# A change to a kernel

A Trainium2 kernel in raw Bass. Each change is traced through the code before it is run; then its result is given, and at the end why.

## The inputs

From the reference program:

~~~python
D_MODEL = 1024
BATCH = 1
SEQ = 512
DEPTH = 2
N_A_LAYERS = DEPTH // 2
N_B_LAYERS = DEPTH - N_A_LAYERS
CHUNK = 128
GMLP_WIDTH = 2 * D_MODEL
GMLP_GROUPS = 16
GMLP_GROUP_DIM = GMLP_WIDTH // GMLP_GROUPS
N_HEADS = 16
HEAD_DIM = D_MODEL // N_HEADS
Q_BLOCK = 128
FFN_HIDDEN = -(-8 * D_MODEL // (3 * 256)) * 256
EPS = 1e-6
DEPTH_2 = 1
D_PLE = 256
M_HEADS = 4
M_QK = 128
M_V = 256
M_WIDTH = M_HEADS * M_V
M_CHUNK = 64
CONV_W = 4
A_HEADS = 8
A_DH = 64
A_WIDTH = A_HEADS * A_DH
IDX_HEADS = 8
IDX_DH = 64
TOPK_MAX = 256
REL_BUCKETS = 32
REL_MAX_DIST = 128
D_MIX = M_WIDTH + A_WIDTH
PROJ_SIZES = [
    M_HEADS * M_QK,
    M_HEADS * M_QK,
    M_WIDTH,
    M_WIDTH,
    M_WIDTH,
    2 * M_HEADS,
    A_WIDTH,
    A_WIDTH,
    A_WIDTH,
    A_WIDTH,
    IDX_HEADS * IDX_DH,
    IDX_DH,
    IDX_HEADS,
]
PROJ_TOTAL = int(sum(PROJ_SIZES))
SPLIT_POINTS = [int(v) for v in np.cumsum(PROJ_SIZES)[:-1]]
_drawn_inputs = setup_inputs
def setup_inputs(seed=0):
    out = dict(first_inputs(seed))
    for name, value in second_inputs(seed + 1).items():
        if name != "x":
            out[name + "_2"] = value
    return out
def setup_inputs(seed=0):
    import zlib
    import numpy as np
    out = dict(_drawn_inputs(seed))
    spreads = {}
    factors = {'pre_mix_g': 2.991,
     'post_ffn_g': 2.735,
     'a_b_in': 8.0,
     'a_ln_g': 8.0,
     'a_ln_b': 48.082,
     'kv_ada_b': 7.92,
     'kv_norm_g': 3.852,
     'k_norm_g': 8.0,
     'b_q_norm_g': 6.575,
     'rel_bias_2': 3.218,
     'm_norm_2': 3.551}
    for name, (base, spread) in spreads.items():
        noise = np.random.default_rng([zlib.crc32(name.encode()), seed]).standard_normal(out[name].shape)
        drawn = base * np.exp(spread * noise) if base else spread * noise
        out[name] = __import__('jax').numpy.asarray(drawn.astype(out[name].dtype))
    for name, factor in factors.items():
        out[name] = (out[name] * factor).astype(out[name].dtype)
    return out
~~~

## The kernel

This version passes the check below. Parts that the changes do not touch are left out, as marked.

~~~python
from contextlib import ExitStack
import numpy as np
import concourse.bass as bass
from concourse import mybir
from concourse.alu_op_type import AluOpType as ALU
F32 = mybir.dt.float32
F32R = mybir.dt.float32r
ACT = mybir.ActivationFunctionType
ds = bass.ds
P = 128
T = 512
NB = T // P
D = 1024
DC = D // P
GW = 2 * D
GC = GW // P
F = 2816
FC = F // P
NH, DH = 16, 64
MH, MQK, MV = 4, 128, 256
AH = 8
# ... lines 22 to 27 left out
COLS = 256
KU = 4
RING = 4
REL_BUCKETS, REL_MAX_DIST = 32, 128
ADA_PE = 4
UROW = 640
# ... lines 34 to 67 left out
        s.unit0, s.group0, s.read0 = unit, group, count[s.reader]
# ... lines 69 to 73 left out
def build_program(nc, io):
    S = number_stages()
    ctx = ExitStack()
    with ctx:
        def sem(name):
            return ctx.enter_context(nc.semaphore(name))
        base = 16512
        cursor = [base]
        def place(name, shape, dt=F32, at=None):
            size = int(np.prod(shape[1:])) * 4
            if at is None:
                at = cursor[0]
                cursor[0] += (size + 31) // 32 * 32
            return nc.alloc_sbuf_tensor_at(name, shape, dt, offset=at)
        K = 1024
# ... lines 89 to 94 left out
        hh = place("hh", [P, DC, T], F32R)
        hl = place("hl", [P, DC, T], F32R)
# ... lines 97 to 100 left out
        ones = place("ones", [P, P])
# ... lines 102 to 106 left out
        scol = place("scol", [P, 8])
        bcol = place("bcol", [P, 8])
        c_act = place("c_act", [P, 8])
# ... lines 110 to 115 stand in the diff
        m_stat = place("m_stat", [P, 5, MH, NB], at=stat_at)
        moments = place("moments", [P, NB, 2])
# ... lines 118 to 123 stand in the diff
        mt = place("mt", [P, 2, NB, MH])
        kvbf = place("kvbf", [16, 1])
        bgate = place("bgate", [MH, 2])
# ... lines 127 to 133 left out
        ph = cursor[0]
# ... lines 135 to 138 left out
        y_hi = place("y_hi", [P, GC, T], F32R, at=ph)
        y_lo = place("y_lo", [P, GC, T], F32R, at=h_at)
        v = place("v", [P, NB, GW], at=ph + 32 * K)
        ada_first = place("ada_first", [P, ADA_PE, DC, COLS], at=ph)
# ... lines 143 to 148 left out
        rows = place("rows", [P, 3, P], at=ph + 80 * K)
        act_hi = place("act_hi", [P, FC, T], F32R, at=ph)
        act_lo = place("act_lo", [P, FC, T], F32R, at=ph + 44 * K)
# ... lines 152 to 164 left out
        wf_lo = place("wf_lo", [P, DC, P], F32R, at=ph + 98 * K)
        wf_hi = place("wf_hi", [P, DC, P], F32R, at=ph + 94 * K)
        og_hi = place("og_hi", [P, DC, T], F32R, at=ph)
        og_lo = place("og_lo", [P, DC, T], F32R, at=ph + 16 * K)
# ... lines 169 to 210 left out
        aux = ctx.enter_context(nc.psum_tensor("aux", [P, 2, T], F32))
        landed = [sem(f"w_landed{s}") for s in range(RING)]
        w_split_hi = sem("w_split_hi")
        w_split = sem("w_split")
        w_used = sem("w_used")
        acc_done = sem("acc_done")
        acc_read = {"act": sem("acc_read_act"), "dve": sem("acc_read_dve")}
        ada_first_in = [sem(f"ada_first_in{s}") for s in range(ADA_PE)]
        ada_landed = [sem("ada_landed0"), sem("ada_landed1")]
        par_in, x_landed, ws_in, b_in_in, q_bias_in, gates_in = (sem(n) for n in (
            "par_in", "x_landed", "ws_in", "b_in_in", "q_bias_in", "gates_in"))
        wf_in, fox_nd_out, xw_in, one_hot_in, rel_u_out, p_landed = (sem(n) for n in (
            "wf_in", "fox_nd_out", "xw_in", "one_hot_in", "rel_u_out", "p_landed"))
        stored, consts, par_t, par_ok, c_ok, xt_ps = (sem(n) for n in (
            "stored", "consts", "par_t", "par_ok", "c_ok", "xt_ps"))
        x_ready, ada_used, ada_ready, ada_sum, ada_col, sq_ready = (sem(n) for n in (
            "x_ready", "ada_used", "ada_ready", "ada_sum", "ada_col", "sq_ready"))
        sq_summed, rs_ready, std_ready, t_ready, h_hi, h_ready = (sem(n) for n in (
            "sq_summed", "rs_ready", "std_ready", "t_ready", "h_hi", "h_ready"))
        sg_ready, a_hi, act_ready, ws_masked, wst_ps, wst_ready = (sem(n) for n in (
            "sg_ready", "a_hi", "act_ready", "ws_masked", "wst_ps", "wst_ready"))
        v_added, v_gelu, ln_moments, ln_std, v_norm, r_ps = (sem(n) for n in (
            "v_added", "v_gelu", "ln_moments", "ln_std", "v_norm", "r_ps"))
        r_read, mix_ps, mix_read, hsq_ready, hs_ps, hstd = (sem(n) for n in (
            "r_read", "mix_ps", "mix_read", "hsq_ready", "hs_ps", "hstd"))
        kq_ready, wf_zero, wf_split_hi, wf_split, f_ps, f_read = (sem(n) for n in (
            "kq_ready", "wf_zero", "wf_split_hi", "wf_split", "f_ps", "f_read"))
        ls_abs, ls_log, fox_d_ready, og_ps, xw_zero, xw_split_hi = (sem(n) for n in (
            "ls_abs", "ls_log", "fox_d_ready", "og_ps", "xw_zero", "xw_split_hi"))
        xw_split, xw_ps, xw_read, ix_ps, ix_relu, ix_added = (sem(n) for n in (
            "xw_split", "xw_ps", "xw_read", "ix_ps", "ix_relu", "ix_added"))
        ix_done, xpad_zero, xpad_ready, conv_ready, conv_used, u_ps = (sem(n) for n in (
            "ix_done", "xpad_zero", "xpad_ready", "conv_ready", "conv_used", "u_ps"))
        row_u_ready, dmask_ready, mz_ready, ogate_ready, fg_ready, em_ready = (sem(n) for n in (
            "row_u_ready", "dmask_ready", "mz_ready", "ogate_ready", "fg_ready", "em_ready"))
        mt_ps, mt_ready, m_staged, gb_ps, gb_ready, qk_ps = (sem(n) for n in (
# ... lines 247 to 254 stand in the diff
                a[n] = sem(f"{kind}_{n}")
        fx.update(q=q_fox, k=k_fox, v=v_fox, pairs=NH // 2, toeplitz=False)
        dx.update(q=aq, k=ak, v=av, pairs=AH // 2, toeplitz=True)
        block = ctx.enter_context(nc.Block())
        def times(eng, n, body, unroll=False):
# ... lines 260 to 270 left out
        def load_unit(sp, st, src, i, j, x):
            n, s, (k0, nk) = unit_no(st, i, j, x), slot_of(st, i, j, x), st.units[j][x]
            sp.wait_ge(w_used, n + 1)
            for dst, ap in src(i, j, k0, nk, raw[:, s, 0:nk, :]):
                sp.dma_start(dst, ap).then_inc(landed[s], 16)
        def columns(w, c0, step):
            def src(i, j, k0, nk, dst):
# ... lines 278 to 281 left out
        def gu_src(w):
            wv = w.rearrange("(k p) (a f) -> p k a f", p=P, a=2)
            def src(i, j, k0, nk, dst):
# ... lines 285 to 318 left out
        ada_w, kv_ada_w = io["ada_w"], io["kv_ada_w"]
        def ada_load(sp, w, c0, step):
            n = step - ADA_PE
            for half in range(2):
                sp.wait_ge(ada_used, 2 * n + half + 1)
                sp.dma_start(ada_raw[:, half], w[half * 512:half * 512 + 512, ds(c0, COLS)].rearrange("(k p) n -> p k n", p=P)) \
                    .then_inc(ada_landed[half], 16)
# ... lines 326 to 329 left out
        def load_stage(sp, name, ada=None, unroll=False, skip=0):
# ... lines 331 to 341 left out
            if unroll or st.iters - first <= 1 or st.per_body % RING:
                for i in range(first, st.iters):
                    body(i)
            else:
# ... lines 346 to 351 stand in the diff
            return acc[:, b // 2, b % 2, :]
        WIDTH = [P * (b + 1) for b in range(NB)]
        OFF = [sum(WIDTH[:b]) for b in range(NB)]
        TW = [P * (NB - s) for s in range(NB)]
        TOFF = [sum(TW[:s]) for s in range(NB)]
        T_BANKS = [(aux[:, 0, :], (0,)), (aux[:, 1, :], (1, 3)), (ada_ps, (2,))]
# ... lines 358 to 370 left out
        def attention_pool(pool, a):
            pool.nop().then_inc(a["mb_ready"], 2)
            def body(i):
                for e in range(2):
# ... lines 375 to 377 left out
                    for b in range(NB):
                        lo = (NB - 1 - b) * P if a["toeplitz"] else 0
                        last = pool.tensor_tensor(a["mb"][:, e, OFF[b]:OFF[b] + WIDTH[b]], a["rb"][:, e, lo:lo + WIDTH[b]],
# ... lines 381 to 471 left out
        def attention_dve(dve, a, ending=None):
# ... lines 473 to 476 left out
            def soft(h, e):
                dve.wait_ge(a["mb_ready"], h + 3)
                dve.wait_ge(a["t_ps"], 3 * h + 3)
                for b in range(NB):
# ... lines 481 to 483 left out
                    dve.tensor_tensor_reduce(a["p"][:, e, part], bank(b)[:, 0:WIDTH[b]], a["mb"][:, e, part], -1.0, 3e38,
                                             ALU.add, ALU.min, negmax[:, e, b:b + 1]).then_inc(a["lg_ready"], 1)
# ... lines 486 to 512 left out
        def lead(eng, name, split, epilogue, following, unroll=False):
# ... lines 514 to 525 left out
        def split_hi(act, st, i, j):
            for x, (_, nk) in enumerate(st.units[j]):
                s = slot_of(st, i, j, x)
                act.wait_ge(landed[s], landed_value(st, i, j, x))
                act.activation(w_hi[:, s, 0:nk, :], raw[:, s, 0:nk, :], ACT.Copy).then_inc(w_split_hi, 1)
        def split_lo(pool, st, i, j):
            for x, (_, nk) in enumerate(st.units[j]):
                s = slot_of(st, i, j, x)
                pool.wait_ge(w_split_hi, unit_no(st, i, j, x) + 1)
                pool.tensor_tensor(w_lo[:, s, 0:nk, :], raw[:, s, 0:nk, :], w_hi[:, s, 0:nk, :].bitcast(F32),
                                   ALU.subtract).then_inc(w_split, 1)
        def wait_sums(eng, st, i, j):
            eng.wait_ge(w_used, done(st, i, j))
        def sums(j):
            return acc[:, j]
        def sums_tok(j):
# ... lines 542 to 568 stand in the diff
            sp.dma_start(b_in[:], io["a_b_in"][0:1, GW:2 * GW].broadcast_to([P, GW])).then_inc(b_in_in, 16)
            sp.wait_ge(par_t, 3)
# ... lines 571 to 576 stand in the diff
            par(rel[:], io["rel_bias_2"], gates_in)
            for j in range(2):
                ada_load(sp, ada_w[0], COLS * (8 + j), 8 + j)
            load_stage(sp, "mlp_u", lambda i, j: ada_load(sp, ada_w[0], COLS * (8 + 2 * i + j), 8 + 2 * i + j), skip=2)
            load_stage(sp, "mlp_v", lambda i, j: ada_load(sp, ada_w[0], COLS * (16 + 2 * i + j), 16 + 2 * i + j))
            def two_kv(i, j):
                for a in range(2):
                    ada_load(sp, kv_ada_w, COLS * (4 * i + 2 * j + a), 24 + 4 * i + 2 * j + a)
            load_stage(sp, "mlp_out", two_kv)
            load_stage(sp, "gu0", lambda i, j: ada_load(sp, ada_w[1], COLS * (2 * i + j), 32 + 2 * i + j))
            load_stage(sp, "down0", lambda i, j: ada_load(sp, ada_w[1], COLS * (22 + j), 54 + j) if i == 0 else None, unroll=True)
            load_stage(sp, "k")
            sp.wait_ge(wf_zero, 1)
            sp.dma_start(wf_raw[:, :, 0:NH], io["kv_w"][:, 2 * D:2 * D + NH].rearrange("(k p) n -> p k n", p=P)).then_inc(wf_in, 16)
# ... lines 591 to 593 left out
            sp.dma_start(io["fox_nd"], gl_f[:, 4, :]).then_inc(fox_nd_out, 16)
# ... lines 595 to 605 left out
            sp.dma_start(one_hot[:], io["one_hot"]).then_inc(one_hot_in, 16)
# ... lines 607 to 609 left out
            sp.dma_start(io["rel_u"], row_u[:].unsqueeze(1).broadcast_to([AH, P, UROW])).then_inc(rel_u_out, 16)
# ... lines 611 to 615 left out
            attention_sp(sp, dx, lambda h: bass.AP(io["rel_u"].tensor, h * P * UROW + P - 1, [[UROW - 1, P], [1, T]]))
            load_stage(sp, "mix_out", skip=1)
            sp.wait_ge(dx["lg_ready"], 4 * AH + 8)
            sp.dma_start(p_in[:], io["p_2"][0, 0].rearrange("(b p) d -> p b d", p=P)).then_inc(p_landed, 16)
            load_stage(sp, "ple")
            sp.wait_ge(out_ready, NB)
            sp.dma_start(io["out"][0].rearrange("(b p) d -> p b d", p=P), x_out[:]).then_inc(stored, 16)
            sp.wait_ge(stored, 16)
# ... lines 624 to 642 stand in the diff
            act.wait_ge(par_ok, 3)
            act.activation(c_act[:], par_b[:, 104:112], ACT.Silu).then_inc(c_ok, 1)
            squares_of_x(0, 0)
            deviation(0)
            split_hi(act, S["mlp_u"], 0, 0)
            hi_chunks("h0", DC, hh)
# ... lines 649 to 662 left out
            act.activation(small[:, 0:NB], moments[:, :, 1], ACT.Sqrt, bias=eps[:]).then_inc(ln_std, 1)
            act.wait_ge(ln_ready, 1)
            for b in range(NB // 2, NB):
                act.activation(v[:, b, :], v[:, b, :], ACT.Identity, bias=ln_shift[:, b:b + 1], scale=small[:, 4 + b:5 + b]).then_inc(v_norm_act, 1)
# ... lines 667 to 689 left out
            def head_norm_epilogue(dst, c0):
                def epi(st, i, j):
# ... lines 692 to 695 left out
                    for m in range(2):
                        act.activation(sq[:, m, :], sums(j)[:, m, :], ACT.Square).then_inc(hsq_ready, 1)
                    t = 4 * i + 2 * j
                    act.activation(dst[:, t:t + 2, :], sums(j), ACT.Copy).then_inc(acc_read["act"], 1)
# ... lines 700 to 704 left out
            def head_deviation(c):
                for m in range(2):
# ... lines 707 to 709 left out
                    act.activation(tmp[:, m, :], aux[:, m, :], ACT.Sqrt, bias=eps[:], scale=1.0 / DH).then_inc(hstd, 1)
            lead(act, "k", split_hi, head_norm_epilogue(k_fox, 0), "v", unroll=True)
            act.wait_ge(wf_in, 16)
            act.activation(wf_hi[:], wf_raw[:], ACT.Copy).then_inc(wf_split_hi, 1)
            def tokens_epilogue(dst):
                def epi(st, i, j):
                    wait_sums(act, st, i, j)
                    c = COLS * (2 * i + j)
                    act.activation(dst[:, :, c:c + COLS], sums_tok(j), ACT.Copy).then_inc(acc_read["act"], 1)
                return epi
            lead(act, "v", split_hi, tokens_epilogue(v_fox), "q", unroll=True)
            def log_sigmoid(parts, ab, n):
                act.wait_ge(ls_abs, n)
                act.activation(ab, ab, ACT.Exp, scale=-1.0)
# ... lines 724 to 731 stand in the diff
                    wait_sums(act, st, i, j)
                    t = 4 * i + 2 * j
                    act.activation(dst[:, t:t + 2, :], sums(j), func).then_inc(acc_read["act"], 1)
                return epi
            lead(act, "gate", split_hi, func_epilogue(gate, ACT.Sigmoid), "fox_out", unroll=True)
            act.wait_ge(kq_ready, 16)
            attention_act(act, fx)
            hi_chunks("og", DC, og_hi)
            lead(act, "fox_out", split_hi, output_epilogue(5, y_fox), "gu1", unroll=True)
# ... lines 741 to 752 left out
            def scaled_epilogue(dst, scale):
                def epi(st, i, j):
                    wait_sums(act, st, i, j)
                    t = 4 * i + 2 * j
                    act.activation(dst[:, t:t + 2, :], sums(j), ACT.Copy, scale=scale).then_inc(acc_read["act"], 1)
                return epi
            lead(act, "ixq", split_hi, scaled_epilogue(ixq, 64.0 ** -0.5), "mqk", unroll=True)
            for n in range(3 * IH):
# ... lines 761 to 764 left out
                act.activation(tmp[:, n % 4, 0:w], aux[:, n % 2, 0:w], ACT.Relu).then_inc(ix_relu, 1)
            def conv_epilogue(st, i, j):
# ... lines 767 to 774 left out
                for m in range(2):
                    dst = mq[:, t + m, :] if t + m < MH else mk[:, t + m - MH, :]
                    act.wait_ge(conv_ready, t + m + 1)
                    act.activation(dst, tmp[:, 2 + m, :], ACT.Silu).then_inc(conv_used, 1)
            lead(act, "mqk", split_hi, conv_epilogue, "mv", unroll=True)
            lead(act, "mv", split_hi, tokens_epilogue(mv), "aqk", unroll=True)
            def aqk_epilogue(st, i, j):
                wait_sums(act, st, i, j)
                t = 4 * i + 2 * j
                dst = aq[:, t:t + 2, :] if t < 4 else ak[:, t - 4:t - 2, :]
                act.activation(dst, sums(j), ACT.Copy, scale=64.0 ** -0.5 if t < 4 else 1.0).then_inc(acc_read["act"], 1)
# ... lines 786 to 810 left out
            act.wait_ge(w_used, S["mix_out"].unit0 + RING)
# ... lines 812 to 837 left out
            act.activation(m_stat[:, 3], m_stat[:, 2], ACT.Sqrt, bias=eps[:], scale=1.0 / MV).then_inc(hm_std, 1)
            attention_act(act, dx)
            hi_chunks("mix", 12, mix_hi)
            def mix_epilogue(st, i, j):
                for m in range(2):
                    k = 4 * i + 2 * j + m
                    act.wait_ge(acc_read["dve"], st.read0 + 2 * i + j + 1 + 2)
                    act.activation(hh[:, k, :], xT[:, k, :], ACT.Copy).then_inc(h_hi, 1)
            lead(act, "mix_out", split_hi, mix_epilogue, "ple", unroll=True)
            hi_chunks("pt", 2, pt_hi, t0=84)
            def ple_epilogue(st, i, j):
                if j == 0:
                    wait_sums(act, st, i, j)
                    if i == 0:
                        act.wait_ge(h_ready, CH["pt"] + 2)
# ... lines 853 to 857 left out
            for b in range(NB):
                act.wait_ge(ot_ps, b + 1)
                act.activation(x_out[:, b, :].rearrange("p (a n) -> p a n", a=2), acc[:, b % 2], ACT.Copy).then_inc(out_ready, 1)
        @block.gpsimd
        def _(pool):
# ... lines 863 to 882 left out
            def lo_chunks(name, n, hi, lo, src=None):
                for k in range(n):
# ... lines 885 to 887 left out
                    pool.tensor_tensor(lo[:, k, :], x, hi[:, k, :].bitcast(F32), ALU.subtract).then_inc(h_ready, 1)
# ... lines 889 to 900 left out
            pool.nop().then_inc(act_ready, 2)
            def gu_epilogue(st, i, j):
                f = 2 * i + j
                pool.wait_ge(a_hi, (FC if st.name == "gu1" else 0) + f + 1)
                pool.tensor_tensor(act_lo[:, ds(f, 1), :], tmp[:, 2 + j:3 + j, :], act_hi[:, ds(f, 1), :].bitcast(F32),
                                   ALU.subtract).then_inc(act_ready, 1)
# ... lines 907 to 917 left out
            pool.tensor_tensor(wf_lo[:], wf_raw[:], wf_hi[:].bitcast(F32), ALU.subtract).then_inc(wf_split, 1)
# ... lines 919 to 928 left out
            pool.wait_ge(w_used, S["ixq"].unit0 + RING)
# ... lines 930 to 945 left out
            def mix_epilogue(st, i, j):
                for m in range(2):
                    k = 4 * i + 2 * j + m
                    pool.wait_ge(h_hi, CH["xg"] + k + 1)
                    pool.tensor_tensor(hl[:, k, :], xT[:, k, :], hh[:, k, :].bitcast(F32), ALU.subtract).then_inc(h_ready, 1)
# ... lines 951 to 954 left out
        def _(pe):
            pe.nop().then_inc(w_used, RING)
            def products(out, pairs, first, last, check=False):
                for n, (w, x) in enumerate(pairs):
                    ins = pe.matmul(out, w, x, start=first and n == 0, stop=last and n == len(pairs) - 1, skip_group_check=check)
                return ins
            def gemm(name, hi, lo, ready, ready0, after=None, unroll=False, second=None):
                st = S[name]
                before = STAGES[STAGES.index(st) - 1] if st.group0 else None
                def body(i):
                    for j in range(2):
                        pe.wait_ge(acc_read[st.reader], st.read0 + 2 * i + j + 1)
                        if before and before.reader != st.reader:
                            pe.wait_ge(acc_read[before.reader], before.read0 + before.groups + j + 1)
                        a_hi, a_lo, a_ready, a_ready0 = second if second and j else (hi, lo, ready, ready0)
                        kc = st.kchunks[j]
# ... lines 971 to 979 stand in the diff
                                        wh, wl = w_hi[:, s, kk, :], w_lo[:, s, kk, :]
                                        ins = products(sums_tok(j)[:, b, :], ((a_hi[:, k, blk], wh), (a_hi[:, k, blk], wl), (a_lo[:, k, blk], wh)),
                                                       k == 0 and b % 2 == 0, k == kc - 1, True)
                                else:
                                    for m in range(2):
                                        col = slice(m * P, (m + 1) * P)
                                        wh, wl = w_hi[:, s, kk, col], w_lo[:, s, kk, col]
                                        ins = products(sums(j)[:, m, :], ((wh, a_hi[:, k, :]), (wh, a_lo[:, k, :]), (wl, a_hi[:, k, :])),
                                                       k == 0, k == kc - 1)
                            ins.then_inc(w_used, 1)
                        if after:
                            after(i, j)
                times(pe, st.iters, body, unroll or st.per_body % RING != 0)
            def ada_column(step, par, setup=False):
                n = step - ADA_PE
                pe.wait_ge(ada_ready, n + 1)
                if not setup:
                    pe.wait_ge(ada_col, n + 1)
                elif n >= 2:
                    pe.wait_ge(ada_col, n - 1)
                for m in range(2):
                    ins = pe.matmul(ada_ps[:, 2 * par + m:2 * par + m + 1], ada_acc[:, par, m * P:(m + 1) * P], ones[:, 0:1],
# ... lines 1002 to 1028 stand in the diff
                pe.transpose(bank(n)[:, 0:r], rows[0:r, n, :], ident[0:r, 0:r]).then_inc(par_t, 1)
            pe.wait_ge(x_landed, 16)
            pe.wait_ge(par_ok, 3)
            banks = [bank(0), bank(1), bank(2), bank(3), ms, ada_ps, aux[:, 0, :], aux[:, 1, :]]
# ... lines 1033 to 1037 left out
            square_sums(0)
            pe.wait_ge(c_ok, 1)
            for s in range(ADA_PE):
                pe.wait_ge(ada_first_in[s], 16)
# ... lines 1042 to 1045 left out
            ins.then_inc(ada_first_ps, 1)
# ... lines 1047 to 1064 left out
            gemm("mlp_v", hh, hl, h_ready, CH["h0"], lambda i, j: ada_column(16 + 2 * i + j, j))
            pe.wait_ge(v_norm, NB // 2)
            pe.wait_ge(v_norm_act, NB // 2)
            pe.wait_ge(r_read, 4)
            for g in range(16):
                if g >= 2:
                    pe.wait_ge(mix_read, g - 1)
                for b in range(NB):
                    ins = pe.matmul(aux[:, g % 2, b * P:(b + 1) * P], v[:, b, g * P:(g + 1) * P], ws_t[:, g, :], start=True, stop=True)
                ins.then_inc(mix_ps, 1)
# ... lines 1075 to 1088 stand in the diff
            def head_squares(c0):
                def after(i, j):
                    c = c0 + 4 * i + 2 * j
                    for t in ([] if c == c0 else [c - 2, c - 1]) + ([c, c + 1] if c == c0 + 6 else []):
                        pe.wait_ge(hsq_ready, t + 1)
                        if t >= 2:
                            pe.wait_ge(hstd, t - 1)
# ... lines 1096 to 1108 stand in the diff
            attention_pe(pe, fx)
            def to_features(src, n, done_sem, read_sem, c0, r0, scale=None):
                for k in range(n):
                    if c0 + k >= 2:
                        pe.wait_ge(read_sem, r0 + k - 1)
                    for b in range(NB):
                        dst, part = aux[:, k % 2, b * P:(b + 1) * P], src[:, b, k * P:(k + 1) * P]
                        if scale is None:
                            ins = pe.transpose(dst, part, ident[:])
                        else:
                            ins = pe.matmul(dst, part, scale(k, b), start=True, stop=True)
# ... lines 1120 to 1133 stand in the diff
            pe.wait_ge(xw_split, 1)
            pe.wait_ge(h_ready, CH["h4"] + DC)
            for n in range(2):
                for k in range(DC):
                    wh, wl = xw_hi[:, k, n * P:(n + 1) * P], xw_lo[:, k, n * P:(n + 1) * P]
                    ins = products(aux[:, n, :], ((wh, hh[:, k, :]), (wh, hl[:, k, :]), (wl, hh[:, k, :])), k == 0, k == DC - 1)
            for b in range(NB):
                blk = slice(b * P, (b + 1) * P)
                for k in range(DC):
                    wh, wl = xw_hi[:, k, 256:264], xw_lo[:, k, 256:264]
                    ins = products(ms[:, b * IH:(b + 1) * IH], ((hh[:, k, blk], wh), (hh[:, k, blk], wl), (hl[:, k, blk], wh)),
# ... lines 1145 to 1148 left out
            pe.wait_ge(acc_read["act"], S["mqk"].read0 + 2)
            for n in range(3 * IH):
                b, h = 1 + n // IH, n % IH
                half = slice(64 * (h % 2), 64 * (h % 2) + 64)
# ... lines 1153 to 1161 left out
            pe.matmul(aux[0:AH, 1, 0:UROW - T], rel[:], one_hot[:, T:UROW], start=True, stop=True).then_inc(u_ps, 1)
# ... lines 1163 to 1183 left out
            pe.wait_ge(acc_read["act"], S["az"].read0 + S["az"].groups + 2)
# ... lines 1185 to 1212 left out
            pe.wait_ge(m_diag_ready, 1)
# ... lines 1214 to 1217 left out
            for k in range(2):
                for b in range(NB):
                    ins = pe.transpose(aux[:, k, b * P:(b + 1) * P], p_in[:, b, k * P:(k + 1) * P], ident[:])
                ins.then_inc(p_t, 1)
# ... lines 1222 to 1224 left out
            pe.wait_ge(xn_ready, DC)
            for b in range(NB):
                if b >= 2:
                    pe.wait_ge(out_ready, b - 1)
                for k in range(DC):
                    ins = pe.transpose(acc[:, b % 2, k // 4, (k % 4) * P:(k % 4 + 1) * P], x_norm[:, k, b * P:(b + 1) * P], ident[:])
                ins.then_inc(ot_ps, 1)
        @block.vector
        def _(dve):
            dve.nop().then_inc(acc_read["dve"], 2)
            dve.nop().then_inc(ada_used, 2)
            def ada_step(step, par, finish=True):
# ... lines 1237 to 1239 left out
                for half in range(2):
                    dve.drain()
                    dve.wait_ge(ada_landed[half], 16 * n + 16)
# ... lines 1243 to 1257 left out
            def inverse_deviation(ev):
                invert(ev)
                dve.wait_ge(rs_ready, ev + 1)
            def invert(ev):
                dve.wait_ge(std_ready, ev + 1)
                dve.reciprocal(small[:, 4:8], small[:, 0:NB])
                dve.drain()
                dve.tensor_tensor(inv_diag[:], ident[:].unsqueeze(1).broadcast_to([P, NB, P]),
                                  small[:, 4:8].unsqueeze(2).broadcast_to([P, NB, P]), ALU.mult).then_inc(diag_ready, 1)
            def free_tmp(c):
                if c >= 4:
                    dve.wait_ge(h_ready, c - 3)
            def normed(name, gain, scale=None, shift=None):
                if scale is None:
                    col = gain
                else:
                    dve.scalar_tensor_tensor(scol[:], scale, 1.0, gain, ALU.add, ALU.mult)
                    col = scol[:]
                for k in range(0, DC, 2):
                    for m in range(2):
                        c = CH[name] + k + m
                        free_tmp(c)
                        dve.tensor_tensor(tmp[:, c % 4, :], xT[:, k + m, :], ms[:], ALU.mult)
                    dve.drain()
                    for m in range(2):
                        c = CH[name] + k + m
# ... lines 1284 to 1289 stand in the diff
                    for m in range(2):
                        dve.tensor_tensor(tmp[:, (k + m) % 4, :], y[:, k + m, :], ms[:], ALU.mult)
                    dve.drain()
                    for m in range(2):
                        dve.scalar_tensor_tensor(xT[:, k + m, :], tmp[:, (k + m) % 4, :], bcol[:, k + m:k + m + 1], xT[:, k + m, :],
                                                 ALU.mult, ALU.add).then_inc(x_ready, 1)
                dve.drain()
            for n, (dst, r) in enumerate(((par_a, 112), (par_b, 112), (par_c, 74))):
                dve.wait_ge(par_t, n + 1)
                dve.tensor_copy(dst[:, 0:r], bank(n)[:, 0:r]).then_inc(par_ok, 1)
# ... lines 1300 to 1310 left out
            dve.wait_ge(ada_first_ps, 1)
# ... lines 1312 to 1319 left out
            for q in range(4):
                dve.wait_ge(wst_ps, q + 1)
                dve.tensor_copy(ws_t[:, 4 * q:4 * q + 4, :].rearrange("p g t -> p (g t)"), aux[:, q % 2, :]).then_inc(wst_ready, 1)
# ... lines 1323 to 1334 left out
            def v_body(i):
                for j in range(2):
# ... lines 1337 to 1339 left out
                    dve.tensor_tensor(v[:, :, ds(c, COLS)], sums_tok(j), b_in[:, ds(c, COLS)].unsqueeze(1).broadcast_to([P, NB, COLS]),
                                      ALU.add).then_inc(acc_read["dve"], 1)
# ... lines 1342 to 1355 left out
            dve.drain().then_inc(ln_ready, 1)
# ... lines 1357 to 1359 left out
            for g in range(16):
                c = CH["y"] + g
                free_tmp(c)
                dve.wait_ge(mix_ps, g + 1)
                dve.scalar_tensor_tensor(tmp[:, c % 4, :].rearrange("p (b t) -> p b t", b=NB), aux[:, g % 2, :].rearrange("p (b t) -> p b t", b=NB),
                                         par_c[:, 34 + g:35 + g], q_bias[:, g:g + 1, :].broadcast_to([P, NB, P]),
                                         ALU.mult, ALU.add).then_inc(mix_read, 1)
                dve.drain()
# ... lines 1368 to 1373 stand in the diff
            normed("h1", par_b[:, 32:40], mod[:, 32:40], mod[:, 24:32])
            def feed_forward(name, l, ada=None):
                st = S[name]
                def body(i):
                    for j in range(2):
# ... lines 1379 to 1382 left out
                        dve.wait_ge(sg_ready, l * FC + f + 1)
                        dve.wait_ge(act_ready, l * FC + f + 1)
                        dve.tensor_tensor(tmp[:, 2 + j, :], sums(j)[:, 1, :], tmp[:, j, :], ALU.mult).then_inc(acc_read["dve"], 1)
                        dve.drain()
                        dve.tensor_copy(act_hi[:, ds(f, 1), :], tmp[:, 2 + j:3 + j, :]).then_inc(a_hi, 1)
                times(dve, st.iters, body)
            feed_forward("gu0", 0, 32)
            for s in (54, 55):
                ada_step(s, s % 2)
# ... lines 1392 to 1397 stand in the diff
            normed("hkv", par_b[:, 64:72], mod[:, 56:64], mod[:, 48:56])
            def head_norm(dst, gain, c0):
                for k in range(DC):
                    c = c0 + k
                    dve.wait_ge(hstd, c + 1)
                    dve.reciprocal(tmp[:, c % 2, :], tmp[:, c % 2, :])
                    dve.drain()
                    dve.scalar_tensor_tensor(dst[:, k, :], dst[:, k, :], gain, tmp[:, c % 2, :], ALU.mult, ALU.mult).then_inc(kq_ready, 1)
# ... lines 1406 to 1417 left out
            dve.wait_ge(f_ps, 1)
            dve.wait_ge(gates_in, 64)
            dve.tensor_scalar(gl_f[:, 0, :], aux[0:NH, 0, :], kvbf[:], None, ALU.add).then_inc(f_read, 1)
# ... lines 1421 to 1423 left out
            normed("h2", par_b[:, 8:16], mod[:, 72:80], mod[:, 64:72])
            head_norm(q_fox, qgain[:], 8)
            attention_dve(dve, fx)
            for k in range(DC):
                c = CH["og"] + k
# ... lines 1429 to 1439 stand in the diff
            normed("h4", par_b[:, 72:80])
            dve.wait_ge(xw_ps, 1)
            dve.tensor_copy(ixk[:], aux[:, 0, :])
            dve.tensor_scalar(iw[:].rearrange("p b h -> p (b h)"), ms[:, 0:NB * IH], IH ** -0.5, None, ALU.mult)
            dve.tensor_copy(sq[0:MH, 0, :], aux[0:MH, 1, :])
            dve.tensor_copy(sq[0:MH, 1, :], aux[32:32 + MH, 1, :])
            dve.memset(xpad[:, :, 0:3], 0.0).then_inc(xpad_zero, 1)
            dve.drain().then_inc(xw_read, 1)
            for n in range(3 * IH):
# ... lines 1449 to 1453 left out
                else:
                    dve.drain()
                    dve.scalar_tensor_tensor(part, tmp[:, n % 4, 0:WIDTH[b]], iw[:, b, h:h + 1], part, ALU.mult, ALU.add).then_inc(ix_added, 1)
# ... lines 1457 to 1503 left out
            dve.tensor_tensor(gate_row[0:MH, :], run_max, sq[0:MH, 1, :], ALU.add).then_inc(fg_ready, 1)
# ... lines 1505 to 1508 left out
            def head_decays(h):
# ... lines 1510 to 1513 left out
                dve.tensor_tensor(tmp[:, 1, :].rearrange("p (b t) -> p b t", b=NB), tmp[:, 0, :].rearrange("p (b t) -> p b t", b=NB),
                                  tri_t[:].unsqueeze(1).broadcast_to([P, NB, P]), ALU.add).then_inc(gb_ready, 1)
# ... lines 1516 to 1521 left out
            def head_outputs(h):
# ... lines 1523 to 1531 left out
                dve.tensor_copy(hm[:, :, ds(h * MV, MV)], aux[:].rearrange("p a (b d) -> p (a b) d", b=2)).then_inc(hm_ready, 1)
# ... lines 1533 to 1544 left out
            def head_scales():
                dve.wait_ge(hm_std, 1)
# ... lines 1547 to 1550 left out
                dve.tensor_tensor(m_diag[:], ident[:].unsqueeze(1).broadcast_to([P, NB * MH, P]),
                                  m_stat[:, 4].rearrange("p h b -> p (h b)").unsqueeze(2).broadcast_to([P, NB * MH, P]), ALU.mult) \
                    .then_inc(m_diag_ready, 1)
            attention_dve(dve, dx, head_scales)
            for k in range(12):
                c = CH["mix"] + k
                free_tmp(c)
                dve.wait_ge(mix_t, k + 1)
# ... lines 1559 to 1561 left out
                else:
                    dve.tensor_tensor(tmp[:, c % 4, :], aux[:, k % 2, :], az[:, k - 8, :], ALU.mult).then_inc(t_ready, 1)
# ... lines 1564 to 1595 left out
def kernel(**inputs):
# ... lines 1597 to 1601 left out
    io = {}
    for name, a in arrays.items():
        io[name.removesuffix("_2") if name in ("w_ple_2", "w_ple_gate_2") else name] = \
            nc.dram_tensor(f"in_{name}", a.shape, F32, kind="ExternalInput").ap()
    io["out"] = nc.dram_tensor("out", (1, T, D), F32, kind="ExternalOutput").ap()
    io["fox_nd"] = nc.dram_tensor("fox_nd", (NH, T), F32, kind="Internal").ap()
    io["rel_u"] = nc.dram_tensor("rel_u", (AH, P, UROW), F32, kind="Internal").ap()
# ... lines 1609 to 1611 left out
~~~

## The check

Each version is built for the chip and then run in the instruction-level simulator with its race detector on. The run must end, and the outputs must be finite and agree with the reference within bounds. A version can fail by a data race, a semaphore race, a deadlock, NaN or inf, wrong values, a read of memory that it has not written, or a refusal by the build. The simulator fills memory that was never written with NaN and refuses most reads of bytes that still belong to an earlier tile. The race detector takes semaphore waits and drains, with what follows from them, as order. Queue order serves between TensorE's matmuls and transposes, except in the row-tile case below; on another engine it does not order a compute instruction's write after an earlier compute instruction's read, whatever the distance. It also counts as data races, when nothing orders them, two engines on one PSUM bank and 32-partition quadrant, reads included; two matmuls from different row tiles of one tiling mode into one bank and quadrant; and two Pool instructions in which different Q7 cores both read or both write the same 16 partitions, the cores being counted from each operand's start partition. A wait on an engine's compute instruction covers its earlier compute instructions. Most reads of SBUF or PSUM bytes last written under another tensor's name are refused, padding included.

## Change 1, to the kernel above

~~~diff
--- before.py
+++ after.py
@@ -110,6 +110,7 @@
         eps = place("eps", [P, 1])
         qgain = place("qgain", [P, 1])
         small = place("small", [P, 8])
+        warm = place("warm", [P, 1])
         ln_shift = place("ln_shift", [P, NB])
         stat_at = cursor[0]
         stats = place("stats", [P, NB, 8, 6])
@@ -118,6 +119,7 @@
         sq = place("sq", [P, 2, T])
         inv_diag = place("inv_diag", [P, NB, P])
         gate_row = place("gate_row", [P, T])
+        sq_acc = place("sq_acc", [P, T], at=cursor[0] - 4 * T)
         tmp = place("tmp", [P, 4, T])
         ada_acc = place("ada_acc", [P, 2, COLS])
         iw = place("iw", [P, NB, IH])
@@ -247,8 +249,8 @@
             "mt_ps", "mt_ready", "m_staged", "gb_ps", "gb_ready", "qk_ps"))
         m_e_ready, m_s_ready, num_ps, r_ready, hm_sq, hm_ready = (sem(n) for n in (
             "m_e_ready", "m_s_ready", "num_ps", "r_ready", "hm_sq", "hm_ready"))
-        mix_t, p_t, xn_ready, ot_ps, out_ready, hm_std, m_diag_ready, diag_ready, ada_first_ps, v_norm_act, ln_ready = (sem(n) for n in (
-            "mix_t", "p_t", "xn_ready", "ot_ps", "out_ready", "hm_std", "m_diag_ready", "diag_ready", "ada_first_ps", "v_norm_act", "ln_ready"))
+        mix_t, p_t, xn_ready, ot_ps, out_ready, hm_std, m_diag_ready, diag_ready, ada_first_ps, v_norm_act, ln_ready, sq_added = (sem(n) for n in (
+            "mix_t", "p_t", "xn_ready", "ot_ps", "out_ready", "hm_std", "m_diag_ready", "diag_ready", "ada_first_ps", "v_norm_act", "ln_ready", "sq_added"))
         for kind, a in (("fox", fx), ("dsa", dx)):
             a["rb_in"] = [sem(f"{kind}_rb_in{e}") for e in range(2)]
             for n in ("mb_ready", "staged", "s_ps", "lg_ready", "e_ready", "t_ps", "pt_act", "pt_dve", "o_ps", "o_read", "sum_read"):
@@ -346,6 +348,10 @@
                 with sp.Fori(first, st.iters) as i:
                     body(i)
         CH = {"h0": 0, "y": 8, "h1": 24, "hkv": 32, "h2": 40, "og": 48, "h3": 56, "h4": 64, "mix": 72, "xg": 84, "pt": 92}
+        SQ_ON_DVE = (1, 3, 5, 7)
+        SQ0 = [0]
+        for ev in range(10):
+            SQ0.append(SQ0[-1] + (1 if ev in SQ_ON_DVE else DC))
         def done(st, i, j):
             return unit_no(st, i, j, len(st.units[j]) - 1) + 1 + RING
         def bank(b):
@@ -542,27 +548,14 @@
             return acc[:, j].rearrange("p a (b n) -> p (a b) n", b=2)
         @block.sync
         def _(sp):
-            def rows128(a):
-                return a.rearrange("(j p) -> j p", p=P)
-            def par(dst, src, s=par_in):
-                sp.dma_start(dst, src).then_inc(s, 16)
-            for r, name in ((0, "pre_mix_g"), (16, "post_mix_g"), (32, "pre_ffn_g"), (48, "post_ffn_g")):
-                par(rows[r:r + 16, 1, :], io[name].rearrange("l (j p) -> (l j) p", p=P))
-            for r, a in ((64, io["kv_norm_g"]), (72, io["norm_in_2"][0]), (80, io["norm_final_2"]),
-                         (88, io["a_b_in"][0, 0:GW]), (104, io["c"][0])):
-                par(rows[r:r + a.shape[0] // P, 1, :], rows128(a))
-            for r, a in ((0, io["ada_b"][0]), (48, io["kv_ada_b"]), (64, io["ada_b"][1])):
-                par(rows[r:r + a.shape[0] // P, 0, :], rows128(a))
-            par(rows[0:32, 2, :], io["conv_w_2"][0].rearrange("w (j p) -> (w j) p", p=P))
-            for half in range(2):
-                par(rows[32:33, 2, half * 64:half * 64 + 64], io["k_norm_g"].rearrange("(a d) -> a d", a=1))
-                par(rows[33:34, 2, half * 64:half * 64 + 64], io["b_q_norm_g"])
-            for r, a in ((34, io["a_ln_g"][0]), (50, io["a_ln_b"][0]), (66, io["m_norm_2"][0])):
-                par(rows[r:r + a.shape[0] // P, 2, :], rows128(a))
             sp.dma_start(x_in[:], io["x"][0].rearrange("(b p) d -> p b d", p=P)).then_inc(x_landed, 16)
+            def first_step(s):
+                sp.dma_start(ada_first[:, s], ada_w[0][:, COLS * s:COLS * (s + 1)].rearrange("(k p) n -> p k n", p=P)).then_inc(ada_first_in[s], 16)
+            ada_load(sp, ada_w[0], COLS * ADA_PE, ADA_PE)
             for s in range(ADA_PE):
-                sp.dma_start(ada_first[:, s], ada_w[0][:, COLS * s:COLS * (s + 1)].rearrange("(k p) n -> p k n", p=P)).then_inc(ada_first_in[s], 16)
-                ada_load(sp, ada_w[0], COLS * (ADA_PE + s), ADA_PE + s)
+                first_step(s)
+                if 0 < s:
+                    ada_load(sp, ada_w[0], COLS * (ADA_PE + s), ADA_PE + s)
             load_group(sp, "mlp_u", 0, 0)
             load_group(sp, "mlp_u", 0, 1)
             sp.dma_start(ws_raw[:], io["a_w_s"][0].rearrange("g t s -> t g s")).then_inc(ws_in, 16)
@@ -571,6 +564,8 @@
             sp.dma_start(q_bias[:].rearrange("p g t -> p (g t)"),
                          io["a_b_s"][0].rearrange("g t -> (g t)").rearrange("(a n) -> a n", a=1).broadcast_to([P, GW])) \
                 .then_inc(q_bias_in, 16)
+            def par(dst, src, s):
+                sp.dma_start(dst, src).then_inc(s, 16)
             par(kvbf[:], io["kv_b_f"].rearrange("(h a) -> h a", a=1), gates_in)
             for a in range(2):
                 par(bgate[:, a:a + 1], io["b_gate_2"][0, a * MH:(a + 1) * MH].rearrange("(h a) -> h a", a=1), gates_in)
@@ -624,19 +619,41 @@
         @block.scalar
         def _(act):
             act.nop().then_inc(acc_read["act"], 2)
+            def rows128(a):
+                return a.rearrange("(j p) -> j p", p=P)
+            def par(dst, src):
+                act.dma_start(dst, src).then_inc(par_in, 16)
+            for r, name in ((0, "pre_mix_g"), (16, "post_mix_g"), (32, "pre_ffn_g"), (48, "post_ffn_g")):
+                par(rows[r:r + 16, 1, :], io[name].rearrange("l (j p) -> (l j) p", p=P))
+            for r, a in ((64, io["kv_norm_g"]), (72, io["norm_in_2"][0]), (80, io["norm_final_2"]),
+                         (88, io["a_b_in"][0, 0:GW]), (104, io["c"][0])):
+                par(rows[r:r + a.shape[0] // P, 1, :], rows128(a))
+            for r, a in ((0, io["ada_b"][0]), (48, io["kv_ada_b"]), (64, io["ada_b"][1])):
+                par(rows[r:r + a.shape[0] // P, 0, :], rows128(a))
+            par(rows[0:32, 2, :], io["conv_w_2"][0].rearrange("w (j p) -> (w j) p", p=P))
+            for half in range(2):
+                par(rows[32:33, 2, half * 64:half * 64 + 64], io["k_norm_g"].rearrange("(a d) -> a d", a=1))
+                par(rows[33:34, 2, half * 64:half * 64 + 64], io["b_q_norm_g"])
+            for r, a in ((34, io["a_ln_g"][0]), (50, io["a_ln_b"][0]), (66, io["m_norm_2"][0])):
+                par(rows[r:r + a.shape[0] // P, 2, :], rows128(a))
             def square(ev, k, src):
-                if 8 * ev + k >= 2:
-                    act.wait_ge(sq_summed, 8 * ev + k - 1)
+                if k >= 2 and ev not in SQ_ON_DVE:
+                    act.wait_ge(sq_summed, SQ0[ev] + k - 1)
+                elif k >= 2:
+                    act.wait_ge(sq_added, DC * SQ_ON_DVE.index(ev) + k - 1)
                 act.activation(sq[:, k % 2, :], src, ACT.Square).then_inc(sq_ready, 1)
             def squares_of_x(ev, x0):
                 for k in range(DC):
                     act.wait_ge(x_ready, x0 + k + 1)
                     square(ev, k, xT[:, k, :])
             def deviation(ev):
-                act.wait_ge(sq_summed, 8 * ev + 8)
+                act.activation(warm[:], eps[:], ACT.Sqrt)
+                act.wait_ge(sq_summed, SQ0[ev + 1])
                 act.activation(small[:, 0:NB], aux[:, 1, 0:NB], ACT.Sqrt, bias=eps[:], scale=1.0 / D).then_inc(std_ready, 1)
-            def hi_chunks(name, n, hi, t0=None):
+            def hi_chunks(name, n, hi, t0=None, free=None):
                 for k in range(n):
+                    if free:
+                        act.wait_ge(w_used, free(k))
                     c = CH[name] + k
                     act.wait_ge(t_ready, (c if t0 is None else t0 + k) + 1)
                     act.activation(hi[:, k, :], tmp[:, c % 4, :], ACT.Copy).then_inc(h_hi, 1)
@@ -724,8 +741,7 @@
                 act.drain()
                 act.activation(ab, ab, ACT.Ln, bias=1.0).then_inc(ls_log, 1)
             log_sigmoid(NH, gl_f[:, 1, :], 1)
-            act.wait_ge(w_used, S["q"].unit0 + RING)
-            hi_chunks("h2", DC, hh)
+            hi_chunks("h2", DC, hh, free=lambda k: S["q"].unit0 - (k < KU) + RING)
             lead(act, "q", split_hi, head_norm_epilogue(q_fox, 8), "gate", unroll=True)
             def func_epilogue(dst, func):
                 def epi(st, i, j):
@@ -971,9 +987,9 @@
                         for x, (k0, nk) in enumerate(st.units[j]):
                             s = slot_of(st, i, j, x)
                             pe.wait_ge(w_split, unit_no(st, i, j, x) + 1)
-                            pe.wait_ge(a_ready, a_ready0 + k0 + nk)
                             for kk in range(nk):
                                 k = k0 + kk
+                                pe.wait_ge(a_ready, a_ready0 + k + 1)
                                 if st.token_major:
                                     for b in range(NB):
                                         blk = slice(b * P, (b + 1) * P)
@@ -1002,27 +1018,24 @@
                                     start=True, stop=True)
                 ins.then_inc(ada_sum, 1)
             def square_sum(ev, k):
-                pe.wait_ge(sq_ready, 8 * ev + k + 1)
+                whole = ev in SQ_ON_DVE
+                if whole:
+                    pe.wait_ge(sq_added, DC * (SQ_ON_DVE.index(ev) + 1))
+                else:
+                    pe.wait_ge(sq_ready, 8 * ev + k + 1)
                 if k == 0 and ev:
                     pe.wait_ge(std_ready, ev)
+                src = sq_acc if whole else sq[:, k % 2, :]
                 for b in range(NB):
-                    ins = pe.matmul(aux[:, 1, b:b + 1], sq[:, k % 2, b * P:(b + 1) * P], ones[:, 0:1], start=k == 0 and b == 0,
-                                    stop=k == DC - 1, skip_group_check=True)
+                    ins = pe.matmul(aux[:, 1, b:b + 1], src[:, b * P:(b + 1) * P], ones[:, 0:1], start=k == 0 and b == 0,
+                                    stop=whole or k == DC - 1, skip_group_check=True)
                 ins.then_inc(sq_summed, 1)
-            def square_sums(ev, k0=0):
-                for k in range(k0, DC):
+            def square_sums(ev):
+                for k in range(1 if ev in SQ_ON_DVE else DC):
                     square_sum(ev, k)
             def spread(ev):
                 pe.wait_ge(diag_ready, ev + 1)
                 pe.matmul(ms[:], ones[:], inv_diag[:].rearrange("p b t -> p (b t)"), start=True, stop=True).then_inc(rs_ready, 1)
-            def group_squares(ev, also=None):
-                def after(i, j):
-                    if also:
-                        also(i, j)
-                    for k in range(2 * (2 * i + j) - 2, 2 * (2 * i + j)):
-                        if k >= 0:
-                            square_sum(ev, k)
-                return after
             pe.wait_ge(consts, 1)
             pe.wait_ge(par_in, 16 * 20)
             for n, r in enumerate((112, 112, 74)):
@@ -1075,14 +1088,14 @@
             def kv_columns(i, j):
                 for a in range(2):
                     ada_column(24 + 4 * i + 2 * j + a, a)
-            gemm("mlp_out", y_hi, y_lo, h_ready, CH["y"], group_squares(1, kv_columns), unroll=True)
-            square_sums(1, 6)
+            gemm("mlp_out", y_hi, y_lo, h_ready, CH["y"], kv_columns, unroll=True)
+            square_sums(1)
             spread(1)
             square_sums(2)
             spread(2)
             gemm("gu0", hh, hl, h_ready, CH["h1"], lambda i, j: ada_column(32 + 2 * i + j, j))
-            gemm("down0", act_hi, act_lo, act_ready, 2, group_squares(3, lambda i, j: ada_column(54 + j, j) if i == 0 else None), unroll=True)
-            square_sums(3, 6)
+            gemm("down0", act_hi, act_lo, act_ready, 2, lambda i, j: ada_column(54 + j, j) if i == 0 else None, unroll=True)
+            square_sums(3)
             spread(3)
             square_sums(4)
             spread(4)
@@ -1096,13 +1109,15 @@
                         pe.matmul(aux[:, t % 2, :], head_ones[:], sq[:, t % 2, :], start=True, stop=True).then_inc(hs_ps, 1)
                 return after
             gemm("k", hh, hl, h_ready, CH["hkv"], head_squares(0), unroll=True)
-            pe.wait_ge(wf_split, 1)
-            pe.wait_ge(hstd, 8)
-            for k in range(DC):
-                ins = products(aux[:, 0, :], ((wf_hi[:, k, :], hh[:, k, :]), (wf_hi[:, k, :], hl[:, k, :]), (wf_lo[:, k, :], hh[:, k, :])),
-                               k == 0, k == DC - 1)
-            ins.then_inc(f_ps, 1)
-            gemm("v", hh, hl, h_ready, CH["hkv"], unroll=True)
+            def forget_gates(i, j):
+                if (i, j) == (1, 0):
+                    pe.wait_ge(wf_split, 1)
+                    pe.wait_ge(hstd, 8)
+                    for k in range(DC):
+                        ins = products(aux[:, 0, :], ((wf_hi[:, k, :], hh[:, k, :]), (wf_hi[:, k, :], hl[:, k, :]), (wf_lo[:, k, :], hh[:, k, :])),
+                                       k == 0, k == DC - 1)
+                    ins.then_inc(f_ps, 1)
+            gemm("v", hh, hl, h_ready, CH["hkv"], forget_gates, unroll=True)
             pe.wait_ge(f_read, 1)
             gemm("q", hh, hl, h_ready, CH["h2"], head_squares(8), unroll=True)
             gemm("gate", hh, hl, h_ready, CH["h2"], unroll=True)
@@ -1120,14 +1135,14 @@
                     ins.then_inc(done_sem, 1)
             pe.wait_ge(fx["o_read"], NH + 2)
             to_features(fx["o"], DC, og_ps, t_ready, 0, CH["og"])
-            gemm("fox_out", og_hi, og_lo, h_ready, CH["og"], group_squares(5), unroll=True)
-            square_sums(5, 6)
+            gemm("fox_out", og_hi, og_lo, h_ready, CH["og"], unroll=True)
+            square_sums(5)
             spread(5)
             square_sums(6)
             spread(6)
             gemm("gu1", hh, hl, h_ready, CH["h3"])
-            gemm("down1", act_hi, act_lo, act_ready, FC + 2, group_squares(7), unroll=True)
-            square_sums(7, 6)
+            gemm("down1", act_hi, act_lo, act_ready, FC + 2, unroll=True)
+            square_sums(7)
             spread(7)
             square_sums(8)
             spread(8)
@@ -1284,6 +1299,14 @@
                         dve.tensor_scalar(tmp[:, c % 4, :], tmp[:, c % 4, :], col[:, k + m:k + m + 1],
                                           shift[:, k + m:k + m + 1] if shift is not None else None,
                                           ALU.mult, ALU.add if shift is not None else ALU.bypass).then_inc(t_ready, 1)
+            def add_squares(ev, k0=0, n=DC):
+                for k in range(k0, k0 + n):
+                    dve.wait_ge(sq_ready, 8 * ev + k + 1)
+                    if k:
+                        dve.tensor_tensor(sq_acc[:], sq_acc[:], sq[:, k % 2, :], ALU.add)
+                    else:
+                        dve.tensor_copy(sq_acc[:], sq[:, 0, :])
+                    dve.drain().then_inc(sq_added, 1)
             def add_normed(y, gain, gate_col):
                 dve.tensor_tensor(bcol[:], gate_col, gain, ALU.mult)
                 for k in range(0, DC, 2):
@@ -1368,6 +1391,8 @@
                 dve.tensor_tensor(tmp[:, c % 4, :], tmp[:, c % 4, :], u[:, g, :], ALU.mult).then_inc(t_ready, 1)
             for s in range(8):
                 ada_step(24 + s, s % 2)
+                if s % 2:
+                    add_squares(1, s - 1, 2)
             inverse_deviation(1)
             add_normed(y_mlp, par_b[:, 16:24], mod[:, 16:24])
             inverse_deviation(2)
@@ -1392,6 +1417,7 @@
             for s in (54, 55):
                 ada_finish(s, s % 2, 56 - ADA_PE)
             dve.drain()
+            add_squares(3)
             inverse_deviation(3)
             add_normed(y_h, par_b[:, 48:56], mod[:, 40:48])
             inverse_deviation(4)
@@ -1429,11 +1455,13 @@
                 free_tmp(c)
                 dve.wait_ge(og_ps, k + 1)
                 dve.tensor_tensor(tmp[:, c % 4, :], aux[:, k % 2, :], gate[:, k, :], ALU.mult).then_inc(t_ready, 1)
+            add_squares(5)
             inverse_deviation(5)
             add_normed(y_fox, par_b[:, 24:32], mod[:, 80:88])
             inverse_deviation(6)
             normed("h3", par_b[:, 40:48], mod[:, 96:104], mod[:, 88:96])
             feed_forward("gu1", 1)
+            add_squares(7)
             inverse_deviation(7)
             add_normed(y_h, par_b[:, 56:64], mod[:, 104:112])
             inverse_deviation(8)
~~~

### Trace

1. Inventory, in diff order.
 - New `warm` [P,1] before `stat_at`. New `sq_acc` [P,T] at `cursor[0] - 4 * T`. New semaphore `sq_added`. New tables `SQ_ON_DVE` and `SQ0`.
 - Sync: 20 parameter loads leave for the scalar queue. `ada_load` of step 4 precedes the first-step loads.
 - Scalar: those loads; new waits in `square`; `warm` and a new count in `deviation`; `free` in `hi_chunks`, used for h2.
 - PE: `a_ready` is waited per chunk; `square_sum` gets a whole form; `group_squares` goes; the forget-gate product moves inside the v gemm.
 - Vector: `add_squares` for ev 1, 3, 5, 7.

2. Address of `sq_acc`. `gate_row` takes 512*4 = 2048 bytes, a multiple of 32, so `cursor[0] - 4*T` is exactly its start. Is `gate_row` live at the same time? Its printed use, `dve.tensor_tensor(gate_row[0:MH, :], ...)`, comes after `normed("h4", ...)`, hence after ev 8. The last `sq_acc` read is ev 7, and `inverse_deviation(7)` waits on `rs_ready`, which PE raises later than that read. A printed write to `gate_row` renews its name on rows 0 to 3. Whether an early fill of its other rows exists is in left-out lines; nothing printed shows one. The new bytes are 32 for `warm`.

3. Counts. `SQ0` is 0, 8, 9, 17, 18, 26, 27, 35, 36, 44, 52, eleven entries, so `SQ0[ev + 1]` is valid at ev 9. PE makes 8 increments of `sq_summed` on even and ev 9 events and 1 on ev 1, 3, 5, 7. `deviation(1)` waits 9 and `deviation(2)` waits 17. These agree.

4. Reuse of `sq`. For ev 2, k=2 the wait is 9+1 = 10, the first matmul of that event, which read slot 0. For ev 3, k=2 the wait is 8*1+1 = 9 on `sq_added`, the drain after the k=0 copy. For k below 2 there is no wait. Could slot 0 still be read? `deviation(ev-1)` on the same queue waited for all of the former event's sums. In whole events those sums follow `sq_added`, raised on drains after the vector reads. Between ev 4 and ev 5 the old wait also reached only the former event's sums, so head-norm order is unaffected by this edit.

5. `sq_acc` itself. Copy at k=0, add at k=1..7, with `dve.drain()` after each, orders every same-engine read after write. PE waits 8, 16, 24, 32 for the four events, the last increments. The ev 3 copy overwrites what PE read in ev 1, and `rs_ready` from PE was waited in between. In `square_sum`, start is set only for b=0 and the other three columns find clear bits in bank aux 1 and overwrite. The Trainium skill's PSUM page describes that behaviour. Operands are fp32 SBUF, legal for PE and vector.

6. Aux bank 1 against vector readers. For ev 1 the last mix read of bank 1 precedes `add_squares` on the vector queue, with drains; the ev 5 og reads likewise. PE's wait on `sq_added` covers both.

7. Deadlock in mlp_out. Vector runs steps 24 and 25, then waits for squares 0 and 1. PE group (0,0) needs none of these squares; its columns 24 and 25 need steps that vector runs before that wait. Act's squares 0 and 1 need group (0,0). k=2 needs `sq_added` 1, given after squares 0. Step 26 may finish column 24, already done by PE. The middle trip, steps 28 and 29 with k=4,5, has the same shape, and the last is k=6,7 after step 31. One more link: `ada_load(27)` waits for step 26, now behind squares 0 and 1. If act splits group (0,1) before the epilogue, sync must have issued that group's units before load 27. The bodies of `load_stage` and `lead` are left out. No printed line places load 27 first; the prelude issues both mlp_u groups before loads 8 and 9. This stays a doubt, not a finding.

8. Other events. Ev 3: `add_squares(3)` follows `ada_finish` of 55, which needs PE's column after group (0,1). Act blocks at k=2, in the epilogue of (0,1), and group (1,1) needs that read; column 55 comes before either, so no cycle. In ev 5, og production ends before `add_squares(5)`, and in ev 7 the feed forward does.

9. Parameter loads. Their count is 4+5+3+1+4+3 = 20, matching `16 * 20`. They sit behind only one nop on act, and act first needs `par_ok` later. The later `par` on sync is defined before `kvbf`. The first-step order is load 4, first 0, first 1, load 5, first 2, load 6, first 3, load 7: all first steps still precede load 7, and load 4 needs only the vector nops.

10. `warm`. The read of `eps` now comes before the `sq_summed` wait. Act has already waited `par_ok` 3, which follows PE's `consts` wait. The filler of `eps` is left out, but this chain covers a fill before `consts`, and the `x_ready` waits cover more. Successive writes of `warm` are separated by PE's `std_ready` wait and act's next `sq_summed` wait.

11. h2 over hkv in `hh`. v has four groups of two units, chunks 0-3 and 4-7. For k<4 the wait is q.unit0-1+RING: the first unit of (1,1) is used, so no later reader of chunks 0-3 exists. For k>=4 all v units are used. Does the moved forget product read later? It sits after group (1,0), ahead of (1,1) on PE; the TensorE page says matmuls complete in program order, so the wait covers it. `hl` is rewritten after the `hh` chunk through `h_hi` on the pool.

12. Forget product. `wf_split` comes from act's `wf_hi` before act's v epilogues, and `hstd` 8 was met before v in the old order. Bank aux 0 is then free, and `f_read` is still waited before q. The product now reads `wf_hi` after v epilogues wrote `v_fox`; the address of `v_fox` is left out.

13. Per-chunk waits: `a_ready0 + k + 1` is at least what chunk k needs; the last equals the old value.

14. Weighing. No printed line gives a fault. The riskiest access is act's unguarded write of `sq[:, 0]` at a new event, closed by `act.wait_ge(sq_summed, SQ0[ev + 1])` in `deviation`. Left over are the `gate_row` alias, the load order around step 27 and the place of `v_fox`. A pass is forecast.

Verdict before the run: it passes the check (chance of passing: 80 in 100).

### Result

The version passed the check.

## Why change 1 passed

A near version deadlocked:

~~~text
DeadlockException: Deadlock detected!
simulate(): machine quiescent with 25 timeline(s) still parked — deadlock:
  core 0 I-12724: parked on SemWait { wait: SyncWait { sync_type: semaphore, id: 137, ant_name: Some("ada_sum"), wait_mode: sem_ge_imm, wait_value: Some(27), wait_reg: None }, receive_overhead_ns: 7 }
  core 0 I-14229: parked on SemWait { wait: SyncWait { sync_type: semaphore, id: 106, ant_name: Some("w_used"), wait_mode: sem_ge_reg, wait_value: None, wait_reg: Some("SP_tmp_557") }, receive_overhead_ns: 0 }
[cut]
~~~

From that version to this one:

~~~diff
--- before.py
+++ after.py
@@ -1300,6 +1300,6 @@
                                           shift[:, k + m:k + m + 1] if shift is not None else None,
                                           ALU.mult, ALU.add if shift is not None else ALU.bypass).then_inc(t_ready, 1)
-            def add_squares(ev):
-                for k in range(DC):
+            def add_squares(ev, k0=0, n=DC):
+                for k in range(k0, k0 + n):
                     dve.wait_ge(sq_ready, 8 * ev + k + 1)
                     if k:
@@ -1392,5 +1392,6 @@
             for s in range(8):
                 ada_step(24 + s, s % 2)
-            add_squares(1)
+                if s % 2:
+                    add_squares(1, s - 1, 2)
             inverse_deviation(1)
             add_normed(y_mlp, par_b[:, 16:24], mod[:, 16:24])
~~~

The easiest place to break was the cycle between Act's squares and the modulation steps during `mlp_out`. `square` for k >= 2 of ev 1 now waits on `sq_added`, raised only by the vector queue. The code keeps it moving with `if s % 2: add_squares(1, s - 1, 2)`.

In the near version `add_squares(1)` came after all eight `ada_step` calls. Group (0,1)'s squares begin at k=2, which needs `sq_added` 1, so Act stops there. Group (1,1) waits for the `acc_read` of group (0,1). That increment, or the next weight splits, likely sits behind the stopped square; the epilogue is left out. The column of step 30 follows group (1,1) and is `ada_sum` number 30 - 4 + 1 = 27, exactly the message's parked value. The vector queue never reaches the adds. The parked `w_used` wait is likely sync's weight loading, a consequence.

In this version squares 0,1 are added after step 25 and 2,3 after step 27, so Act is free before column 30 is needed. The rule comes from the code's waits and in-order queues; the message fits it. Chip behaviour: not run.

The trace in hindsight. The forecast was right. Step 7 decided it: it walked steps against squares and left one doubt, the order of load 27, which the pass settles for the simulator. It never counted `ada_sum`.
Step 10 is false for the events in `SQ_ON_DVE`: warm writes are "separated by PE's `std_ready` wait and act's next `sq_summed` wait". In `deviation(1)` the `sq_summed` 9 wait follows the warm write, and the squares before it wait on `sq_added`. The order comes from `invert`'s `std_ready` wait on the vector queue, ahead of `add_squares(1)`.
Steps 2, 7, 10, 11 and 12 leaned on left-out lines: `gate_row` fills, load order, the `eps` fill, v's units, `v_fox`'s place. The pass settles these in the simulator.

To carry over. When a reduction moves to a queue that also waits for later products of the same GEMM, count which group each wait needs, and check that the consumer runs before any wait whose group depends on it.
